# A change to a kernel

A Trainium2 kernel in raw Bass. Each change is traced through the code before it is run; then its result is given, and at the end why.

## The inputs

From the reference program:

~~~python
D_MODEL = 1024
BATCH = 1
SEQ = 128
DEPTH = 2
DEC_BATCH = 1
DEC_SEQ = 256
PAST_LEN = 128
GRID_W = 64
N_MIXERS = 2
N_A_LAYERS = (DEPTH + 1) // 2
N_B_LAYERS = DEPTH // 2
A_HEAD_DIM = 64
A_HEADS = D_MODEL // A_HEAD_DIM
A_KV_HEADS = 4
B_HEAD_DIM = 64
B_HEADS = D_MODEL // (2 * B_HEAD_DIM)
N_EXPERTS = 16
N_GROUPS = 4
EXPERTS_PER_GROUP = N_EXPERTS // N_GROUPS
TOP_K = 2
D_EXPERT = 512
N_MOD = 6
ROPE_THETA = 10000.0
Q_BLOCK = 128
EPS = 1e-6
kernel_name = 'hybrid_diffusion_gqa_diffattn_grouped_moe_step'
_drawn_inputs = setup_inputs
def setup_inputs(seed: int = 0) -> dict:
    key = jax.random.key(seed)
    ks = jax.random.split(key, 32)
    f32 = jnp.float32
    nrm = lambda k, shape, s: jax.random.normal(k, shape, f32) * s
    D = D_MODEL
    return {
        'x_prompt': nrm(ks[0], (BATCH, SEQ, D), 1.0),
        'x_sample': nrm(ks[1], (DEC_BATCH, DEC_SEQ, D), 1.0),
        'cache_k_a': nrm(ks[2], (DEC_BATCH, N_A_LAYERS, PAST_LEN, A_KV_HEADS, A_HEAD_DIM), 1.0),
        'cache_v_a': nrm(ks[3], (DEC_BATCH, N_A_LAYERS, PAST_LEN, A_KV_HEADS, A_HEAD_DIM), 1.0),
        'cache_k_b': nrm(ks[4], (DEC_BATCH, N_B_LAYERS, PAST_LEN, B_HEADS, 2, B_HEAD_DIM), 1.0),
        'cache_v_b': nrm(ks[5], (DEC_BATCH, N_B_LAYERS, PAST_LEN, B_HEADS, 2 * B_HEAD_DIM), 1.0),
        'c': nrm(ks[6], (DEC_BATCH, D), 1.0),
        'c_ctx': nrm(ks[7], (D,), 1.0),
        'w_mod': nrm(ks[8], (DEPTH, D, N_MOD * D), 0.5 * D ** -0.5),
        'b_mod': nrm(ks[9], (DEPTH, N_MOD * D), 0.02),
        'g_attn': 1.0 + nrm(ks[10], (DEPTH, D), 0.02),
        'g_ffn': 1.0 + nrm(ks[11], (DEPTH, D), 0.02),
        'w_qkv_a': nrm(ks[12], (N_A_LAYERS, D, (A_HEADS + 2 * A_KV_HEADS) * A_HEAD_DIM), D ** -0.5),
        'w_o_a': nrm(ks[13], (N_A_LAYERS, A_HEADS * A_HEAD_DIM, D), (A_HEADS * A_HEAD_DIM) ** -0.5),
        'g_q_a': 1.0 + nrm(ks[14], (N_A_LAYERS, A_HEAD_DIM), 0.02),
        'g_k_a': 1.0 + nrm(ks[15], (N_A_LAYERS, A_HEAD_DIM), 0.02),
        'w_qkv_b': nrm(ks[16], (N_B_LAYERS, D, 3 * D), D ** -0.5),
        'w_o_b': nrm(ks[17], (N_B_LAYERS, D, D), D ** -0.5),
        'lam_q1': nrm(ks[18], (N_B_LAYERS, B_HEAD_DIM), 0.1),
        'lam_k1': nrm(ks[19], (N_B_LAYERS, B_HEAD_DIM), 0.1),
        'lam_q2': nrm(ks[20], (N_B_LAYERS, B_HEAD_DIM), 0.1),
        'lam_k2': nrm(ks[21], (N_B_LAYERS, B_HEAD_DIM), 0.1),
        'g_sub_b': 1.0 + nrm(ks[22], (N_B_LAYERS, 2 * B_HEAD_DIM), 0.02),
        'w_router': nrm(ks[23], (D, N_EXPERTS), D ** -0.5),
        'b_router': nrm(ks[24], (N_EXPERTS,), 0.01),
        'w_gate': nrm(ks[25], (DEPTH, N_EXPERTS, D, D_EXPERT), D ** -0.5),
        'w_up': nrm(ks[26], (DEPTH, N_EXPERTS, D, D_EXPERT), D ** -0.5),
        'w_down': nrm(ks[27], (DEPTH, N_EXPERTS, D_EXPERT, D), D_EXPERT ** -0.5),
        'g_final': 1.0 + nrm(ks[28], (D,), 0.02),
    }
def setup_inputs(seed=0):
    import zlib
    import numpy as np
    out = dict(_drawn_inputs(seed))
    spreads = {}
    factors = {'g_attn': 2.943,
     'g_q_a': 8.0,
     'g_k_a': 3.014,
     'lam_q2': 2.893,
     'lam_k2': 2.685,
     'g_sub_b': 25.651,
     'g_final': 7.495,
     'cache_k_a': 8.0,
     'cache_v_a': 8.0,
     'cache_k_b': 8.0,
     'cache_v_b': 8.0}
    for name, (base, spread) in spreads.items():
        noise = np.random.default_rng([zlib.crc32(name.encode()), seed]).standard_normal(out[name].shape)
        drawn = base * np.exp(spread * noise) if base else spread * noise
        out[name] = __import__('jax').numpy.asarray(drawn.astype(out[name].dtype))
    for name, factor in factors.items():
        out[name] = (out[name] * factor).astype(out[name].dtype)
    return out
~~~

## The kernel

This version passes the check below. Parts that the changes do not touch are left out, as marked.

~~~python
from contextlib import ExitStack
import numpy as np
import concourse.bass as bass
from concourse import mybir
F32 = mybir.dt.float32
I32 = mybir.dt.int32
ALU = mybir.AluOpType
ACT = mybir.ActivationFunctionType
X = mybir.AxisListType.X
P = 128
D = 1024
NT = 3
KC = D // P
# ... lines 14 to 19 left out
TILES = E + XT
# ... lines 21 to 23 left out
NSLOT = 6
N_MOD = 6
C_ID, C_UP, C_ONE = 0, 128, 256
C_COS, C_SIN = 384, 512
C_HALF, C_REVE, C_REVG, C_THR = 640, 641, 657, 661
C_N = 666
# ... lines 30 to 53 left out
def hybrid_step_kernel(nc, t_):
    with ExitStack() as ctx:
        def sb(name, shape, dt=F32):
            return ctx.enter_context(nc.sbuf_tensor(name, shape, dt))
        sems = {}
        def S(name):
            if name not in sems:
                sems[name] = ctx.enter_context(nc.semaphore(name))
            return sems[name]
# ... lines 63 to 73 left out
        def at(name, l, n):
            if name.endswith("_more"):
                return tile_sem(name, l), n
            return S(name), n + (FIRST[name] if l == 1 else 0)
# ... lines 78 to 83 left out
        gate_bc = sb("gate_bc", [P, 2, D])
        cf = sb("cf", [P, C_N])
        ci = sb("ci", [P, 12 + 2 * TILES], I32)
        modsb = sb("modsb", [P, 12, P])
        cs = sb("cs", [P, KC, 32])
        cvec = sb("cvec", [P, 2, KC])
        gcol = sb("gcol", [P, 2, KC])
        colp = sb("colp", [P, 2, 2, KC])
        a1 = sb("a1", [P, 2, KC])
# ... lines 93 to 95 left out
        rope_qk = sb("rope_qk", [P, 2, 2, 2, 64])
        gsub = sb("gsub", [P, P])
        small = sb("small", [P, 16])
# ... lines 99 to 106 stand in the diff
        tick = sb("tick", [1, TILES])
        lst = sb("lst", [P, 2 * TILES], I32)
        gi = sb("gi", [P, 2 * TILES], I32)
        PS = ctx.enter_context(nc.psum_tensor("PS", [P, 8, 512], F32))
        ident = cf[:, C_ID:C_ID + P]
        upper = cf[:, C_UP:C_UP + P]
        ones = cf[:, C_ONE:C_ONE + P]
        W_R1, W_R2, W_R3, W_V, W_KT, W_P, W_SQ = 0, 3072, 6144, 9216, 13312, 17408, 18944
# ... lines 115 to 117 left out
        hT = r1.rearrange("p (k n) -> p k n", k=KC)
        qT = r1.rearrange("p (k n) -> p k n", k=KC)
        xn = r2.rearrange("p (t n) -> p t n", t=NT)
        q = xn
        k_ = r3.rearrange("p (t n) -> p t n", t=NT)
# ... lines 123 to 126 left out
        pr_ = work[:, W_P:W_P + 1536].rearrange("p (i m n) -> p i m n", i=2, m=2)
        gate_flat = gate_bc[:].rearrange("p a b -> p (a b)")
        ptt = gate_flat[:, 0:1536].rearrange("p (i m n) -> p i m n", i=2, m=2)
# ... lines 130 to 135 left out
        gbc = work[:, W_V:W_V + 1024]
        junk = [work[:, W_R2 + 1024 * t:W_R2 + 1024 * (t + 1)] for t in range(NT)]
        hTr = work[:, W_V + 1024:W_V + 3072].rearrange("p (i b n) -> p i b n", i=2, b=2)
        sbc = work[:, W_KT:W_KT + 4096].rearrange("p (v m n) -> p v m n", v=2, m=2)
# ... lines 140 to 143 left out
        sg = work[:, W_X + 2048:W_X + 2560].rearrange("p (b n) -> p b n", b=2)
        hE = work[:, W_X + 2560:W_X + 3072].rearrange("p (b n) -> p b n", b=2)
        hTt = work[:, W_X + 3072:W_X + 3584].rearrange("p (b c n) -> p b c n", b=2, c=2)
# ... lines 147 to 153 stand in the diff
            jobs, n = [], 0
            def add(kind, l, j):
                nonlocal n
                jobs.append((kind, l, j, n % NSLOT, n // NSLOT))
                n += 1
            for j in range(4):
                add("mod", 0, j)
            for j in range(3):
# ... lines 162 to 171 stand in the diff
        place = {}
        for kind, l, j, s, _u in jobs:
            place[(kind, l, j)] = (s, uses[s])
# ... lines 175 to 178 left out
        jobs_b = [("qkv", 1, j) for j in range(6)] + [("wo", 1, j) for j in range(2)]
        for n, (kind, l, j) in enumerate(jobs_b):
# ... lines 181 to 192 left out
        def _(sp):
            freed = [None] * NSLOT
            def load(kind, l, j):
# ... lines 196 to 200 left out
                sp.dma_start(ring[:, s, :].rearrange("p (k n) -> p k n", k=KC), chunk_src(src, j)).then_inc(w_ready[s], 16)
            def expert(l, e, par):
                for m, w in enumerate((t_["w_gate"], t_["w_up"], t_["w_down"])):
                    s = 3 * par + m
                    src = w[l, bass.ds(e, 1)]
# ... lines 206 to 210 left out
            def experts(l):
                for par in range(2):
                    for m, s, a in expert(l, par, par):
                        sp.wait_ge(*freed[s])
                        sp.dma_start(a["dst"], a["src"]).then_inc(w_ready[s], 16)
                with sp.Fori(1, E // 2) as i:
                    for par in range(2):
                        for m, s, a in expert(l, 2 * i + par, par):
                            sp.wait_ge(*at("gu_main" if m < 2 else "down_main", l, 2 * i + (par - 1)))
# ... lines 220 to 229 stand in the diff
        def _(pool):
            def bc(ap1d):
                return ap1d.partition_broadcast(P)
            pool.memset(cs[:], 0.0).then_inc(S("cs_zero"), 1)
            for l in range(2):
                pool.dma_start(mod_d[l], t_["b_mod"][l].partition_broadcast(2)).then_inc(S("mod_bias"), 32)
            pool.memset(work[:, W_R3:W_X], 0.0).then_inc(S("work_zero"), 1)
            for l in range(2):
                pool.dma_start(gcol[:, l, :], t_["g_attn"][l].rearrange("(p k) -> p k", k=KC)).then_inc(S("ld_par"), 16)
            pool.dma_start(gqk[:, 0, :], bc(t_["g_q_a"][0])).then_inc(S("ld_par"), 16)
            pool.dma_start(gqk[:, 1, :], bc(t_["g_k_a"][0])).then_inc(S("ld_par"), 16)
            pool.dma_start(gsub[:], bc(t_["g_sub_b"][0])).then_inc(S("ld_par"), 16)
            for i, n in enumerate(("lam_q1", "lam_k1", "lam_q2", "lam_k2")):
                pool.dma_start(lamv[:, i, :], bc(t_[n][0])).then_inc(S("ld_par"), 16)
            pool.dma_start(wr[:], t_["w_router"].rearrange("(p k) e -> p k e", k=KC)).then_inc(S("ld_par"), 16)
            pool.dma_start(br[:], bc(t_["b_router"])).then_inc(S("ld_par"), 16)
            pool.wait_ge(S("ld_const"), 32)
            for l in range(2):
                pool.dma_start(list_ds[l].rearrange("(p c) w -> p (c w)", p=CAP), ci[0:CAP, 12:]).then_inc(S("list_init"), 16)
            def mod_store(l, part):
                lo, hi = (0, 4) if part == 0 else (4, 12)
                pool.wait_ge(S("mod_bias"), 64)
                pool.wait_ge(*at("mod_sb", l, hi))
                for vec in range(2):
                    pool.dma_start(mod_d[l, vec].rearrange("(n g c) -> g n c", g=4, c=P)[:, lo:hi, :],
                                   modsb[vec:P:32, lo:hi, :], accum_op=ALU.add).then_inc(S("mod_stored"), 16)
            def mod_cols(l):
                pool.wait_ge(*at("mod_stored", l, 32 if l == 0 else 64))
                for vec in range(2):
                    pool.dma_start(colp[:, vec, :, :],
                                   mod_d[l, vec, 0:2 * D].rearrange("(m p k) -> p m k", m=2, k=KC)).then_inc(S("ld_cols"), 16)
            def row_bc(dst, l, vec, m, sem):
                pool.dma_start(dst, bc(mod_d[l, vec, m * D:(m + 1) * D])).then_inc(S(sem), 16)
# ... lines 263 to 269 left out
            def states(l):
                n = 256 if l == 0 else 1024
                pool.wait_ge(*at("qkv_copied", l, 9 if l == 0 else 18))
                pool.dma_start(t_[f"state_v{l}"], v[:, 0, 0:n]).then_inc(S("state_out"), 16)
                if l == 0:
                    pool.wait_ge(*at("qk_ready", 0, 1))
                pool.dma_start(t_[f"state_k{l}"], k_[:, 0, 0:n]).then_inc(S("state_out"), 16)
            def ffn_rows(l):
                pool.wait_ge(*at("o_done", l, 24))
                for vec in range(2):
                    row_bc(gate_bc[:, vec, :], l, vec, 2, "ld_gate_attn")
                pool.dma_start(gbc, bc(t_["g_ffn"][l])).then_inc(S("ld_rows"), 16)
                for vec in range(2):
# ... lines 283 to 289 stand in the diff
                pool.wait_ge(*at("rows_ready", l, 1))
                pool.wait_ge(S("list_init"), 32)
                for k in range(2 * NT):
                    pool.indirect_dma_start(list_ds[l], bass.IndirectOffsetOnAxis(ap=rti[:, k:k + 1], axis=0),
                                            ci[:, 2 * k:2 * k + 2], None).then_inc(S("listed"), 16)
# ... lines 295 to 331 left out
                    gathered(e - 2)
                gathered(E - 2)
# ... lines 334 to 339 stand in the diff
                pool.wait_ge(*at("tiles_done", l, 1))
                for_each_more(scatter, tile_sem("scattered_more", l))
                pool.wait_ge(*at("scattered", l, 16 * E))
                for t in range(NT):
                    pool.dma_start(yk[:, t::NT, :].rearrange("p k (h n) -> p k h n", h=2),
                                   y_ds[l].rearrange("(k t p h) n -> t p k h n", k=2, p=P, h=2)[t]).then_inc(S(f"ld_y{t}"), 16)
            mod_store(0, 0)
            mod_cols(0)
            cache(0)
# ... lines 349 to 358 stand in the diff
            cache(1)
            states(1)
            ffn_rows(1)
            moe_dmas(1)
            pool.dma_start(ubuf, bc(t_["g_final"])).then_inc(S("ld_gf"), 16)
            for t in range(NT):
                pool.wait_ge(S("y_ready"), t + 1)
                dst = t_["y_prompt"] if t == 0 else t_["y_sample"][P * (t - 1):P * t, :]
# ... lines 367 to 374 stand in the diff
            return slice(0, P) if t == 0 else slice(P, 4 * P)
        QK_BANK = (1, 3, 5, 6)
# ... lines 377 to 387 left out
        def _(pe):
# ... lines 389 to 393 left out
            def mod_slot(l, j):
                s = slot_ready("mod", l, j)
                if l == 0 and j == 0:
                    pe.wait_ge(S("cs_ready"), 1)
                if j or l:
                    pe.wait_ge(*at("mod_sb", l, j))
                for k in range(KC):
                    for g in range(4):
# ... lines 402 to 411 stand in the diff
            def project(l, kind, nslots, lhs, ready, then=None):
                for j in range(nslots):
                    s = slot_ready(kind, l, j)
                    for t in range(NT):
# ... lines 416 to 418 left out
                        else:
                            pe.wait_ge(*at(f"{kind}_copied", l, n - NT + 1))
                        for k in range(KC):
                            mm = pe.matmul(PS[:, 2 * t, :], lhs[:, k, P * t:P * (t + 1)], ring[:, s, 512 * k:512 * (k + 1)],
                                           start=(k == 0), stop=(k == KC - 1))
                        mm.then_inc(S(f"{kind}_done"), 1)
                        if then and j == nslots - 1 and t:
# ... lines 426 to 431 stand in the diff
            def qk_transposes(l):
                pe.wait_ge(*at("ld_cache", l, 32))
                for n, (what, b, a, cnt) in enumerate(qk_groups(l)):
# ... lines 435 to 442 left out
                    for c in range(cnt):
                        i = a + c
                        if what == "k":
                            src = kc[:, P * i:P * (i + 1)] if b == 3 else k_[:, b, P * i:P * (i + 1)]
                        else:
                            src = q[:, b, P * i:P * (i + 1)]
                        tr = pe.transpose(PS[:, QK_BANK[n % 4], P * c:P * (c + 1)], src, ident)
                    tr.then_inc(S("qk_turned"), 1)
            def scores(l, i):
                t, pr = steps[i]
                nk = P * len(blocks_of(t))
# ... lines 454 to 460 left out
                for m in range(2):
                    mm = pe.matmul(PS[:, 2 * (i % 2) + m, 0:nk], qT[64 * m:64 * m + 64, pr, P * t:P * (t + 1)],
                                   kT[64 * m:64 * m + 64, pr // 4 if l == 0 else pr, kcols(t)], start=True, stop=True)
                mm.then_inc(S("s_done"), 1)
# ... lines 465 to 477 stand in the diff
                bl = blocks_of(t)
                pe.wait_ge(*at("pT_act", l, i + 1))
                if l == 0:
                    pe.wait_ge(*at("pT_dve", l, i + 1))
                if i or l:
                    pe.wait_ge(*at("o_copied", l, i))
                for m in range(2 if l == 0 else 1):
                    for c, b in enumerate(bl):
                        if l == 0:
                            g = 2 * (pr // 4) + m
                            out, vals = PS[:, 6, 64 * m:64 * m + 64], v[:, b, 64 * g:64 * g + 64]
                        else:
                            out, vals = PS[:, 6, 0:P], v[:, b, P * pr:P * (pr + 1)]
                        mm = pe.matmul(out, ptt[:, i % 2, m, P * c:P * (c + 1)], vals, start=(c == 0), stop=(c == len(bl) - 1))
# ... lines 492 to 506 stand in the diff
                    pe.wait_ge(*(at("o_copied", 0, 8 * (t + 1)) if l == 0 else (S("o_ready"), t + 1)))
                    for c in range(4):
                        tr = pe.transpose(PS[:, g, P * c:P * (c + 1)], q[:, t, 4 * half + c::KC], ident)
                    tr.then_inc(S("o_turned"), 1)
# ... lines 511 to 515 left out
            def logits(l, t):
                pe.wait_ge(*at("h_ready", l, t + 1))
                B = (1, 3) if t % 2 == 0 else (5, 7)
# ... lines 519 to 521 left out
                for half in range(2):
# ... lines 523 to 525 left out
                    tr.then_inc(S("hr_turned"), 1)
# ... lines 527 to 541 left out
            def experts(l):
# ... lines 543 to 605 left out
                    expert(i, 0)
                    expert(i, 1)
# ... lines 608 to 631 stand in the diff
            chain = [0]
            def link(ins):
                chain[0] += 1
                ins.then_inc(S("dve_chain"), 1)
                dve.wait_ge(S("dve_chain"), chain[0])
            def done(ins, sem, n):
                sem = S(sem) if isinstance(sem, str) else sem
                ins.then_inc(sem, 1)
                dve.wait_ge(sem, n)
            roots = [0]
            def rstd(n, inv_n, o=0):
                roots[0] += 1
# ... lines 644 to 654 stand in the diff
                for vec in range(2):
# ... lines 656 to 670 stand in the diff
                    for t in range(2):
                        cos, sin = (cf[:, o + 64 * t:o + 64 * (t + 1)] for o in (C_COS, C_SIN))
# ... lines 673 to 676 left out
                        for f in range(2):
                            ins = dve.tensor_tensor(o4[:, :, f, :], s4[:, :, f, :], g4[:, :, 1 - f, :], ALU.mult)
# ... lines 679 to 719 left out
            def evac_group(l, n, what, b, a, cnt, copy):
                src = PS[:, QK_BANK[n % 4], 0:P * cnt].rearrange("p (c n) -> p c n", c=cnt)
                dst = (kT if what == "k" else qT)[:, a:a + cnt, P * b:P * (b + 1)]
# ... lines 723 to 728 left out
            def row_max(l, i):
                t, pr = steps[i]
                nk = P * len(blocks_of(t))
                dve.wait_ge(*at("s_done", l, i + 1))
                dve.tensor_reduce(nm[:, i % 2, :], PS[:, 2 * (i % 2):2 * (i % 2) + 2, 0:nk], X, ALU.max,
                                  negate=True).then_inc(S("nm_ready"), 1)
# ... lines 735 to 761 stand in the diff
            def sub_norm(t):
                dve.wait_ge(S("o_squared"), 8 * (t + 1))
                rstd(8, 1.0 / P, 8 * t)
                for h in range(8):
                    ins = dve.scalar_tensor_tensor(q[:, t, P * h:P * (h + 1)], q[:, t, P * h:P * (h + 1)],
                                                   rs[:, 8 * t + h:8 * t + h + 1], gsub[:], ALU.mult, ALU.mult)
# ... lines 768 to 780 stand in the diff
                dve.wait_ge(*at("state_out", l, 32))
                for g in range(0, 6, 2):
                    dve.wait_ge(*at("o_turned", l, g + 1))
                    dve.tensor_copy(oT[:, 0:4, P * (g // 2):P * (g // 2 + 1)],
# ... lines 785 to 794 stand in the diff
                        done(dve.tensor_tensor(tmp2[:, 0:512], PS[:, 2 * t, :], gate_bc[:, min(t, 1), 512 * j:512 * (j + 1)],
                                               ALU.mult), *at("wo_copied", l, n + 1))
# ... lines 797 to 800 left out
            def norm_ffn(l, t):
                dve.wait_ge(*at("sq_ffn", l, t + 1))
                rstd(1, 1.0 / D, t)
                vec = min(t, 1)
# ... lines 805 to 893 left out
            def experts(l):
# ... lines 895 to 934 left out
                take_x(0, 512)
                with dve.Fori(0, E - 2) as e:
# ... lines 937 to 955 stand in the diff
                link(dve.tensor_reduce(small[:, i:i + 1], lamv[:, 2 * i, :], X, ALU.add))
            dve.tensor_scalar(gsub[:], gsub[:], 1.0 - lam0, None, ALU.mult).then_inc(S("lam_dots"), 1)
# ... lines 958 to 963 left out
            attention(0)
            oT_even(0)
# ... lines 966 to 975 stand in the diff
            oT_even(1)
# ... lines 977 to 1002 stand in the diff
                act.wait_ge(S("a1_ready" if l == 0 else "a1_ready_b"), 1)
                for g in range(1, 6, 2):
                    t = g // 2
                    vec = min(t, 1)
                    act.wait_ge(*at("xn_turned", l, g + 1))
                    for c in range(4):
                        ins = act.activation(hT[:, 4 + c, P * t:P * (t + 1)], PS[:, g, P * c:P * (c + 1)], ACT.Identity,
                                             scale=a1[:, vec, 4 + c:5 + c], bias=colp[:, vec, 0, 4 + c:5 + c])
                    ins.then_inc(S("hT_act"), 1)
            def take_qkv(l, js):
                for j in js:
                    for t in range(NT):
                        act.wait_ge(*at("qkv_done", l, NT * j + t + 1))
                        src = PS[:, 2 * t, :]
# ... lines 1017 to 1028 left out
                        ins.then_inc(S("qkv_copied"), 1)
            def square_heads(name, src, nh, o, copied):
                act.wait_ge(S("qkv_copied"), copied)
                for t in range(NT):
                    n = nh * 64
                    act.activation(sqb[:, o + n * t:o + n * (t + 1)], src[:, t, 0:n], ACT.Square).then_inc(S(name), 1)
            def qk_odd(l):
                for n, (what, b, a, cnt) in enumerate(qk_groups(l)):
                    if n % 2 == 1:
                        act.wait_ge(*at("qk_turned", l, n + 1))
                        src = PS[:, QK_BANK[n % 4], 0:P * cnt].rearrange("p (c n) -> p c n", c=cnt)
                        act.copy((kT if what == "k" else qT)[:, a:a + cnt, P * b:P * (b + 1)], src).then_inc(S("qkT_act"), 1)
            def exps(l, i):
                t, pr = steps[i]
                nk = P * len(blocks_of(t))
# ... lines 1044 to 1053 stand in the diff
                nk = P * len(blocks_of(t))
                m = 1 if l == 0 else 0
# ... lines 1056 to 1062 stand in the diff
                if i >= 2:
                    act.wait_ge(S("o_squared"), i - 1)
                act.activation(sqo[:, i % 2, :], q[:, t, P * pr:P * (pr + 1)], ACT.Square,
                               accum_out=ss[:, 8 * t + pr:8 * t + pr + 1]).then_inc(S("o_squared"), 1)
# ... lines 1067 to 1085 stand in the diff
                act.wait_ge(*at("state_out", l, 32))
                for g in range(1, 6, 2):
                    act.wait_ge(*at("o_turned", l, g + 1))
                    act.copy(oT[:, 4:8, P * (g // 2):P * (g // 2 + 1)],
                             PS[:, g, :].rearrange("p (c n) -> p c n", c=4)).then_inc(S("oT_act"), 1)
            def route(l):
                for t in range(NT):
                    act.wait_ge(*at("x_attn", l, NT + t + 1))
                    act.activation(junk[t], x[:, t, :], ACT.Square, accum_out=ss[:, t:t + 1]).then_inc(S("sq_ffn"), 1)
# ... lines 1095 to 1098 left out
                    act.copy(hTr[:, t % 2, 1, :], PS[:, 3 if t % 2 == 0 else 7, :]).then_inc(S("hr_act"), 1)
                act.wait_ge(*at("lg_ready", l, 1))
                act.activation(R(48, 48), R(48, 48), ACT.Sigmoid).then_inc(S("sig_ready"), 1)
            def experts(l):
# ... lines 1103 to 1128 left out
                        take_y(0, (e - 1) * 512, e)
                expert(0, first=True)
                with act.Fori(1, E) as e:
# ... lines 1132 to 1159 stand in the diff
                    root(48)
# ... lines 1161 to 1180 stand in the diff
_OUTS = [("y_prompt", (128, 1024)), ("y_sample", (256, 1024)), ("state_k0", (128, 256)), ("state_v0", (128, 256)),
         ("state_k1", (128, 1024)), ("state_v1", (128, 1024))]
def kernel(**inputs):
# ... lines 1184 to 1187 left out
    cf, ci = shape_constants()
# ... lines 1189 to 1198 left out
~~~

## The check

Each version is built for the chip and then run in the instruction-level simulator with its race detector on. The run must end, and the outputs must be finite and agree with the reference within bounds. A version can fail by a data race, a semaphore race, a deadlock, NaN or inf, wrong values, a read of memory that it has not written, or a refusal by the build. The simulator fills memory that was never written with NaN and refuses most reads of bytes that still belong to an earlier tile. The race detector takes semaphore waits and drains, with what follows from them, as order. Queue order serves between TensorE's matmuls and transposes, except in the row-tile case below; on another engine it does not order a compute instruction's write after an earlier compute instruction's read, whatever the distance. It also counts as data races, when nothing orders them, two engines on one PSUM bank and 32-partition quadrant, reads included; two matmuls from different row tiles of one tiling mode into one bank and quadrant; and two Pool instructions in which different Q7 cores both read or both write the same 16 partitions, the cores being counted from each operand's start partition. A wait on an engine's compute instruction covers its earlier compute instructions. Most reads of SBUF or PSUM bytes last written under another tensor's name are refused, padding included.

## Change 1, to the kernel above

~~~diff
--- before.py
+++ after.py
@@ -99,8 +99,8 @@
         ss = sb("ss", [P, 64])
         rs = sb("rs", [P, 64])
         nm = sb("nm", [P, 2, 2])
-        sm = sb("sm", [P, 2, 2])
-        rsm = sb("rsm", [P, 2, 2])
+        sm = sb("sm", [P, 4, 2])
+        rsm = sb("rsm", [P, 4, 2])
         work = sb("work", [P, 19456])
         rti = sb("rti", [P, 6], I32)
         nxi = sb("nxi", [P, E + 1], I32)
@@ -147,7 +147,7 @@
         yk = work[:, 0:6144].rearrange("p (j n) -> p j n", j=6)
         ubuf = work[:, 6144:7168]
         assert W_X + 3584 <= 19456
-        rt = modsb[:].rearrange("p a b -> p (a b)")
+        rt = work[:, W_V + 3072:W_V + 4096]
         def R(a, n):
             return rt[:, a:a + n]
         def plan():
@@ -162,10 +162,12 @@
                 add("qkv", 0, j)
             for j in range(4, 12):
                 add("mod", 0, j)
-            for j in range(12):
+            for j in range(6):
                 add("mod", 1, j)
             for j in range(2):
                 add("wo", 0, j)
+            for j in range(6, 12):
+                add("mod", 1, j)
             return jobs, n
         jobs, _ = plan()
         uses = [0] * NSLOT
@@ -220,10 +222,20 @@
                             sp.dma_start(a["dst"], a["src"]).then_inc(w_ready[s], 16)
                 for s in range(NSLOT):
                     freed[s] = at("gu_main" if s % 3 < 2 else "down_main", l, E - 1 + s // 3)
-            for kind, l, j, _s, _u in jobs:
+            sp.dma_start(cvec[:, 0, :], t_["c_ctx"].rearrange("(p k) -> p k", k=KC)).then_inc(S("ld_c"), 16)
+            sp.dma_start(cvec[:, 1, :], t_["c"][0].rearrange("(p k) -> p k", k=KC)).then_inc(S("ld_c"), 16)
+            sp.dma_start(x[:, 0, :], t_["x_prompt"][0]).then_inc(S("ld_x"), 16)
+            sp.dma_start(x[:, 1:3, :], t_["x_sample"][0].rearrange("(t p) n -> p t n", p=P)).then_inc(S("ld_x"), 16)
+            sp.dma_start(cf[:], t_["consts"]).then_inc(S("ld_const"), 16)
+            sp.dma_start(ci[:], t_["iconsts"]).then_inc(S("ld_const"), 16)
+            for n, (kind, l, j, _s, _u) in enumerate(jobs):
+                if n == NSLOT:
+                    sp.wait_ge(S("ld_cols"), 32)
                 load(kind, l, j)
             experts(0)
-            for kind, l, j in jobs_b:
+            for n, (kind, l, j) in enumerate(jobs_b):
+                if n == 2:
+                    sp.wait_ge(S("ld_y2"), 16)
                 load(kind, l, j)
             experts(1)
         @block.gpsimd
@@ -283,7 +295,6 @@
                     row_bc(sbc[:, vec, 0, :], l, vec, 3, "ld_rows")
                     row_bc(sbc[:, vec, 1, :], l, vec, 4, "ld_rows")
             def moe_dmas(l):
-                pool.wait_ge(*at("mod_stored", 1, 64))
                 for t in range(NT):
                     pool.wait_ge(*at("h_ready", l, t + 1))
                     pool.dma_start(h_ds[l].rearrange("(t p h) n -> t p (h n)", t=NT, h=2)[t], hperm[:, t, :]).then_inc(S("h_stored"), 16)
@@ -334,6 +345,11 @@
                 gathered(E - 1)
                 for vec in range(2):
                     row_bc(gate_bc[:, vec, :], l, vec, 5, "ld_gate_ffn")
+                if l == 0:
+                    mod_store(1, 1)
+                    pool.wait_ge(*at("hT_act", 0, 3))
+                    pool.wait_ge(*at("hT_dve", 0, 3))
+                    mod_cols(1)
                 for e in range(E):
                     pool.wait_ge(*at("y_main", l, e + 2))
                     scatter(e, S("scattered"))
@@ -349,10 +365,7 @@
             mod_store(0, 1)
             states(0)
             mod_store(1, 0)
-            mod_store(1, 1)
-            pool.wait_ge(*at("hT_act", 0, 3))
-            pool.wait_ge(*at("hT_dve", 0, 3))
-            mod_cols(1)
+            pool.wait_ge(*at("mod_stored", 0, 64))
             ffn_rows(0)
             moe_dmas(0)
             pool.wait_ge(*at("x_moe", 0, 3))
@@ -367,8 +380,13 @@
                 pool.dma_start(dst, yk[:, t, :]).then_inc(S("y_out"), 16)
             pool.wait_ge(S("y_out"), 16 * NT)
         steps = [(t, pr) for t in range(NT) for pr in range(8)]
-        MOD1_AT = (2, 5, 8, 10, 12, 14, 16, 18, 20, 22, 24, 25)
-        SUB_AT = (11, 19, 25)
+        MOD_BEFORE = [(0, 4), (0, 5), (0, 6)]
+        MOD_WITHIN = {i: slot for i, slot in zip((0, 2, 4, 6, 8, 10, 12, 14, 16, 19, 22),
+                                                 [(0, j) for j in range(7, 12)] + [(1, j) for j in range(6)])}
+        MOD_AFTER = [(1, j) for j in range(6, 12)]
+        SUB_AT = (11, 19, 26)
+        def pT_bank(l, i, m):
+            return 4 + m if l == 0 else 4 + i % 2
         def blocks_of(t):
             return [0] if t == 0 else [1, 2, 3]
         def kcols(t):
@@ -402,10 +420,10 @@
                         mm = pe.matmul(PS[32 * g:32 * g + 32, 7, 0:P], cs[:, k, :],
                                        ring[:, s, 512 * k + P * g:512 * k + P * (g + 1)], start=(k == 0), stop=(k == KC - 1))
                 mm.then_inc(S("mod_ps"), 1)
-            def norm_transposes(l):
-                for g in range(6):
-                    t, half = g // 2, g % 2
-                    pe.wait_ge(*at("xn_ready", l, t + 1))
+            def norm_transposes(l, t):
+                pe.wait_ge(*at("xn_ready", l, t + 1))
+                for half in range(2):
+                    g = 2 * t + half
                     for c in range(4):
                         tr = pe.transpose(PS[:, g, P * c:P * (c + 1)], xn[:, t, 4 * half + c::KC], ident)
                     tr.then_inc(S("xn_turned"), 1)
@@ -426,6 +444,9 @@
                             then(t - 1)
             def hT_ready(l):
                 def f(t):
+                    if l == 1:
+                        for u in ((0, 1), (2,), ())[t]:
+                            norm_transposes(1, u)
                     pe.wait_ge(*at("hT_dve", l, t + 1))
                     pe.wait_ge(*at("hT_act", l, t + 1))
                 return f
@@ -465,13 +486,14 @@
             def turn_p(l, i):
                 t, pr = steps[i]
                 pe.wait_ge(*(at("p_ready", 0, i + 1) if l == 0 else (S("a_ready"), i + 1)))
-                if i or l:
+                if l == 0 and i:
                     pe.wait_ge(*at("pT_act", l, i))
-                if i and l == 0:
                     pe.wait_ge(*at("pT_dve", l, i))
+                elif l:
+                    pe.wait_ge(*at("pT_act", l, max(i - 1, 0)))
                 for m in range(2 if l == 0 else 1):
                     for c in range(len(blocks_of(t))):
-                        tr = pe.transpose(PS[:, 4 + m, P * c:P * (c + 1)], pr_[:, i % 2, m, P * c:P * (c + 1)], ident)
+                        tr = pe.transpose(PS[:, pT_bank(l, i, m), P * c:P * (c + 1)], pr_[:, i % 2, m, P * c:P * (c + 1)], ident)
                 tr.then_inc(S("p_turned"), 1)
             def times_v(l, i):
                 t, pr = steps[i]
@@ -492,15 +514,15 @@
                 mm.then_inc(S("o_done"), 1)
             def attention(l):
                 n = len(steps)
-                for i in range(n + 2):
+                for i in range(n + 3):
+                    if 2 <= i < n + 2:
+                        turn_p(l, i - 2)
                     if i < n:
                         scores(l, i)
-                    if l == 0 and i in MOD1_AT:
-                        mod_slot(1, MOD1_AT.index(i))
-                    if 1 <= i <= n:
-                        turn_p(l, i - 1)
-                    if i >= 2:
-                        times_v(l, i - 2)
+                    if l == 0 and i in MOD_WITHIN:
+                        mod_slot(*MOD_WITHIN[i])
+                    if i >= 3:
+                        times_v(l, i - 3)
             def o_transposes(l):
                 for g in range(6):
                     t, half = g // 2, g % 2
@@ -608,24 +630,28 @@
                 expert(E // 2 - 1, 0)
                 expert(E // 2 - 1, 1, last=True)
                 down(0, E // 2 - 1, 1, E)
-            pe.wait_ge(S("ld_const"), 32)
             for l in range(2):
                 if l == 0:
                     mod_slot(0, 0)
-                norm_transposes(l)
-                if l == 0:
-                    for j in range(1, 4):
-                        mod_slot(0, j)
+                    mod_slot(0, 1)
+                    pe.wait_ge(S("ld_const"), 32)
+                    for t in range(NT):
+                        norm_transposes(0, t)
+                    mod_slot(0, 2)
+                    mod_slot(0, 3)
                 project(l, "qkv", 3 if l == 0 else 6, hT, hT_ready(l))
                 if l == 0:
-                    for j in range(4, 12):
-                        mod_slot(0, j)
+                    for slot in MOD_BEFORE:
+                        mod_slot(*slot)
                 qk_transposes(l)
                 attention(l)
                 o_transposes(l)
                 project(l, "wo", 2, oT, oT_ready(l), lambda t, l=l: logits(l, t))
                 logits(l, 2)
                 ranks(l)
+                if l == 0:
+                    for slot in MOD_AFTER:
+                        mod_slot(*slot)
                 experts(l)
         @block.vector
         def _(dve):
@@ -644,11 +670,10 @@
                 dve.tensor_scalar(rs[:, o:o + n], ss[:, o:o + n], inv_n, EPS, ALU.mult, ALU.add).then_inc(S("var_ready"), 1)
                 dve.wait_ge(S("std_ready"), roots[0])
                 link(dve.reciprocal(rs[:, o:o + n], rs[:, o:o + n]))
-            def norm_attn(l):
-                dve.wait_ge(*at("sq_attn", l, NT))
-                rstd(NT, 1.0 / D)
-                for t in range(NT):
-                    dve.tensor_scalar(xn[:, t, :], x[:, t, :], rs[:, t:t + 1], None, ALU.mult).then_inc(S("xn_ready"), 1)
+            def norm_attn(l, t):
+                dve.wait_ge(*at("sq_attn", l, t + 1))
+                rstd(1, 1.0 / D, t)
+                dve.tensor_scalar(xn[:, t, :], x[:, t, :], rs[:, t:t + 1], None, ALU.mult).then_inc(S("xn_ready"), 1)
             def cols(l):
                 dve.wait_ge(*at("ld_cols", l, 32))
                 dve.wait_ge(S("ld_par"), 16 * 11)
@@ -656,15 +681,13 @@
                     ins = dve.scalar_tensor_tensor(a1[:, vec, :], colp[:, vec, 1, :], 1.0, gcol[:, l, :], ALU.add, ALU.mult)
                 ins.then_inc(S("a1_ready" if l == 0 else "a1_ready_b"), 1)
                 dve.wait_ge(S("a1_ready" if l == 0 else "a1_ready_b"), 1)
-            def hT_even(l):
-                for g in range(0, 6, 2):
-                    t = g // 2
-                    vec = min(t, 1)
-                    dve.wait_ge(*at("xn_turned", l, g + 1))
-                    for c in range(4):
-                        ins = dve.tensor_scalar(hT[:, c, P * t:P * (t + 1)], PS[:, g, P * c:P * (c + 1)],
-                                                a1[:, vec, c:c + 1], colp[:, vec, 0, c:c + 1], ALU.mult, ALU.add)
-                    ins.then_inc(S("hT_dve"), 1)
+            def hT_even(l, t):
+                vec = min(t, 1)
+                dve.wait_ge(*at("xn_turned", l, 2 * t + 1))
+                for c in range(4):
+                    ins = dve.tensor_scalar(hT[:, c, P * t:P * (t + 1)], PS[:, 2 * t, P * c:P * (c + 1)],
+                                            a1[:, vec, c:c + 1], colp[:, vec, 0, c:c + 1], ALU.mult, ALU.add)
+                ins.then_inc(S("hT_dve"), 1)
             def rope_tables():
                 link(dve.tensor_scalar(gqk[:, 0, :], gqk[:, 0, :], 0.125, None, ALU.mult))
                 for w in range(2):
@@ -735,27 +758,33 @@
             def after_exp(l, i):
                 t, pr = steps[i]
                 nk = P * len(blocks_of(t))
+                r = rsm[:, i % 4, :]
                 dve.wait_ge(*at("p_ready", l, i + 1))
-                if l == 0 and i >= 2:
-                    dve.wait_ge(S("o_copied"), i - 1)
-                link(dve.reciprocal(rsm[:, i % 2, :], sm[:, i % 2, :]))
                 if l == 0:
-                    dve.wait_ge(*at("p_turned", l, i + 1))
-                    if i >= 2:
-                        dve.wait_ge(*at("o_done", l, i - 1))
-                    dve.tensor_copy(ptt[:, i % 2, 0, 0:nk], PS[:, 4, 0:nk]).then_inc(S("pT_dve"), 1)
-                else:
-                    dve.tensor_tensor(rsm[:, i % 2, 1:2], rsm[:, i % 2, 1:2], small[:, 4:5], ALU.mult)
-                    link(dve.tensor_scalar(pr_[:, i % 2, 0, 0:nk], pr_[:, i % 2, 0, 0:nk], rsm[:, i % 2, 0:1], None, ALU.mult))
-                    dve.scalar_tensor_tensor(pr_[:, i % 2, 0, 0:nk], pr_[:, i % 2, 1, 0:nk], rsm[:, i % 2, 1:2],
-                                             pr_[:, i % 2, 0, 0:nk], ALU.mult, ALU.add).then_inc(S("a_ready"), 1)
+                    if i >= 4:
+                        dve.wait_ge(S("o_copied"), i - 3)
+                    dve.reciprocal(r, sm[:, i % 4, :]).then_inc(S("rsm_ready"), 1)
+                    return
+                link(dve.reciprocal(r, sm[:, i % 4, :]))
+                dve.tensor_tensor(r[:, 1:2], r[:, 1:2], small[:, 4:5], ALU.mult)
+                link(dve.tensor_scalar(pr_[:, i % 2, 0, 0:nk], pr_[:, i % 2, 0, 0:nk], r[:, 0:1], None, ALU.mult))
+                dve.scalar_tensor_tensor(pr_[:, i % 2, 0, 0:nk], pr_[:, i % 2, 1, 0:nk], r[:, 1:2],
+                                         pr_[:, i % 2, 0, 0:nk], ALU.mult, ALU.add).then_inc(S("a_ready"), 1)
+            def take_pT(i):
+                t, pr = steps[i]
+                nk = P * len(blocks_of(t))
+                dve.wait_ge(*at("p_turned", 0, i + 1))
+                if i >= 2:
+                    dve.wait_ge(*at("o_done", 0, i - 1))
+                dve.tensor_copy(ptt[:, i % 2, 0, 0:nk], PS[:, 4, 0:nk]).then_inc(S("pT_dve"), 1)
             def take_o(l, i):
                 t, pr = steps[i]
                 dve.wait_ge(*at("o_done", l, i + 1))
                 if l == 0:
                     dst = q[:, t, :].rearrange("p (m f d) -> p m f d", m=2, f=2)[:, pr // 4, :, 64 * (pr % 4):64 * (pr % 4) + 64]
                     src = PS[:, 6, 0:P].rearrange("p (f d) -> p f d", f=2)
-                    dve.tensor_tensor(dst, src, rsm[:, i % 2, :].unsqueeze(2).to_broadcast([P, 2, 64]),
+                    dve.wait_ge(S("rsm_ready"), i + 1)
+                    dve.tensor_tensor(dst, src, rsm[:, i % 4, :].unsqueeze(2).to_broadcast([P, 2, 64]),
                                       ALU.mult).then_inc(S("o_copied"), 1)
                 else:
                     dve.tensor_copy(q[:, t, P * pr:P * (pr + 1)], PS[:, 6, 0:P]).then_inc(S("o_copied"), 1)
@@ -768,13 +797,15 @@
                 done(ins, "o_ready", t + 1)
             def attention(l):
                 n = len(steps)
-                for i in range(n + 2):
+                for i in range(n + 3):
+                    if l == 0 and 2 <= i < n + 2:
+                        take_pT(i - 2)
                     if i < n:
                         row_max(l, i)
                     if 1 <= i <= n:
                         after_exp(l, i - 1)
-                    if i >= 2:
-                        take_o(l, i - 2)
+                    if i >= 3:
+                        take_o(l, i - 3)
                     if l == 1 and i in SUB_AT:
                         sub_norm(SUB_AT.index(i))
             def oT_even(l):
@@ -785,10 +816,12 @@
                                     PS[:, g, :].rearrange("p (c n) -> p c n", c=4)).then_inc(S("oT_dve"), 1)
             def attn_to_ffn(l):
                 dve.wait_ge(*at("ld_gate_attn", l, 32))
-                dve.wait_ge(*at("ld_rows", l, 80))
-                for vec in range(2):
-                    link(dve.scalar_tensor_tensor(sbc[:, vec, 1, :], sbc[:, vec, 1, :], 1.0, gbc, ALU.add, ALU.mult))
                 for j in range(2):
+                    if j == 1:
+                        dve.wait_ge(*at("ld_rows", l, 80))
+                        for vec in range(2):
+                            ins = dve.scalar_tensor_tensor(sbc[:, vec, 1, :], sbc[:, vec, 1, :], 1.0, gbc, ALU.add, ALU.mult)
+                        link(ins)
                     for t in range(NT):
                         n = NT * j + t
                         dve.wait_ge(*at("wo_done", l, n + 1))
@@ -937,19 +970,23 @@
                     expert(e)
                 expert(E - 2, 1)
                 expert(E - 1, 0)
-            def combine(l):
-                dve.wait_ge(*at("ld_gate_ffn", l, 32))
-                for t in range(NT):
-                    dve.wait_ge(*at("y_scaled", l, t + 1))
-                    link(dve.scalar_tensor_tensor(yk[:, t, :], yk[:, NT + t, :], small[:, 11 + t:12 + t], yk[:, t, :], ALU.mult, ALU.add))
-                    link(dve.tensor_tensor(yk[:, t, :], yk[:, t, :], gate_bc[:, min(t, 1), :], ALU.mult))
-                    done(dve.tensor_tensor(x[:, t, :], x[:, t, :], yk[:, t, :], ALU.add), *at("x_moe", l, t + 1))
+            def combine(l, t):
+                dve.wait_ge(*at("y_scaled", l, t + 1))
+                link(dve.scalar_tensor_tensor(yk[:, t, :], yk[:, NT + t, :], small[:, 11 + t:12 + t], yk[:, t, :], ALU.mult, ALU.add))
+                link(dve.tensor_tensor(yk[:, t, :], yk[:, t, :], gate_bc[:, min(t, 1), :], ALU.mult))
+                done(dve.tensor_tensor(x[:, t, :], x[:, t, :], yk[:, t, :], ALU.add), *at("x_moe", l, t + 1))
+            def last_norm(t):
+                dve.wait_ge(S("sq_final"), t + 1)
+                rstd(1, 1.0 / D, t)
+                dve.scalar_tensor_tensor(yk[:, t, :], x[:, t, :], rs[:, t:t + 1], ubuf, ALU.mult, ALU.mult).then_inc(S("y_ready"), 1)
             dve.memset(small[:], 0.0).then_inc(S("small_zero"), 1)
             dve.wait_ge(S("small_zero"), 1)
             dve.wait_ge(S("ld_x"), 32)
-            norm_attn(0)
+            for t in range(NT):
+                norm_attn(0, t)
             cols(0)
-            hT_even(0)
+            for t in range(NT):
+                hT_even(0, t)
             lam0 = 0.8 - 0.6 * float(np.exp(-0.3))
             for i in range(2):
                 link(dve.tensor_tensor(lamv[:, 2 * i, :], lamv[:, 2 * i, :], lamv[:, 2 * i + 1, :], ALU.mult))
@@ -966,10 +1003,15 @@
             attn_to_ffn(0)
             route(0)
             experts(0)
-            combine(0)
-            norm_attn(1)
             cols(1)
-            hT_even(1)
+            dve.wait_ge(*at("ld_gate_ffn", 0, 32))
+            for t in range(NT + 2):
+                if t < NT:
+                    combine(0, t)
+                if 1 <= t <= NT:
+                    norm_attn(1, t - 1)
+                if t >= 2:
+                    hT_even(1, t - 2)
             qk_norm_rope(1)
             qk_even(1)
             attention(1)
@@ -977,26 +1019,29 @@
             attn_to_ffn(1)
             route(1)
             experts(1)
-            combine(1)
-            dve.wait_ge(S("sq_final"), NT)
-            rstd(NT, 1.0 / D)
+            dve.wait_ge(*at("ld_gate_ffn", 1, 32))
             dve.wait_ge(S("ld_gf"), 16)
-            for t in range(NT):
-                dve.scalar_tensor_tensor(yk[:, t, :], x[:, t, :], rs[:, t:t + 1], ubuf, ALU.mult, ALU.mult).then_inc(S("y_ready"), 1)
+            for t in range(NT + 1):
+                if t < NT:
+                    combine(1, t)
+                if t >= 1:
+                    last_norm(t - 1)
         @block.scalar
         def _(act):
-            def squares(tag, dst, before):
-                for t in range(NT):
-                    act.wait_ge(*before(t))
-                    act.activation(dst(t), x[:, t, :], ACT.Square, accum_out=ss[:, t:t + 1]).then_inc(S(f"sq_{tag}"), 1)
+            def square(tag, dst, t):
+                act.activation(dst, x[:, t, :], ACT.Square, accum_out=ss[:, t:t + 1]).then_inc(S(f"sq_{tag}"), 1)
+                root(1, t)
+            def scale_y(l, t):
+                act.wait_ge(*at(f"ld_y{t}", l, 16))
+                act.activation(yk[:, t, :], yk[:, t, :], ACT.Identity, scale=small[:, 8 + t:9 + t]).then_inc(S("y_scaled"), 1)
             roots = [0]
             def root(n, o=0):
                 roots[0] += 1
                 act.wait_ge(S("var_ready"), roots[0])
                 act.activation(rs[:, o:o + n], rs[:, o:o + n], ACT.Sqrt).then_inc(S("std_ready"), 1)
             def take_mod(l, j):
-                if l == 1 and j == 0:
-                    act.wait_ge(S("mod_stored"), 64)
+                if l == 1 and j in (0, 4):
+                    act.wait_ge(S("mod_stored"), 32 if j == 0 else 64)
                 act.wait_ge(*at("mod_ps", l, j + 1))
                 act.copy(modsb[:, j, :], PS[:, 7, 0:P]).then_inc(S("mod_sb"), 1)
             def hT_odd(l):
@@ -1044,10 +1089,11 @@
                 act.wait_ge(*at("nm_ready", l, i + 1))
                 if i >= 2:
                     act.wait_ge(*at("p_turned", l, i - 1))
-                    act.wait_ge(*(at("pT_dve", 0, i - 1) if l == 0 else (S("a_ready"), i - 1)))
+                if i >= 4 and l == 0:
+                    act.wait_ge(S("rsm_ready"), i - 3)
                 for m in range(2):
                     ins = act.activation(pr_[:, i % 2, m, 0:nk], PS[:, 2 * (i % 2) + m, 0:nk], ACT.Exp,
-                                         bias=nm[:, i % 2, m:m + 1], accum_out=sm[:, i % 2, m:m + 1])
+                                         bias=nm[:, i % 2, m:m + 1], accum_out=sm[:, i % 4, m:m + 1])
                 ins.then_inc(S("p_ready"), 1)
             def take_pT(l, i):
                 t, pr = steps[i]
@@ -1056,7 +1102,7 @@
                 act.wait_ge(*at("p_turned", l, i + 1))
                 if i >= 2:
                     act.wait_ge(*at("o_done", l, i - 1))
-                act.copy(ptt[:, i % 2, m, 0:nk], PS[:, 4 + m, 0:nk]).then_inc(S("pT_act"), 1)
+                act.copy(ptt[:, i % 2, m, 0:nk], PS[:, pT_bank(l, i, m), 0:nk]).then_inc(S("pT_act"), 1)
             def square_o(i):
                 t, pr = steps[i]
                 act.wait_ge(*at("o_copied", 1, i + 1))
@@ -1067,19 +1113,19 @@
             def attention(l):
                 n = len(steps)
                 squared = 0
-                for i in range(n + 2):
+                for i in range(n + 3):
+                    if 2 <= i < n + 2:
+                        take_pT(l, i - 2)
                     if i < n:
                         exps(l, i)
-                    if l == 0 and i in MOD1_AT:
-                        take_mod(1, MOD1_AT.index(i))
-                    if 1 <= i <= n:
-                        take_pT(l, i - 1)
+                    if l == 0 and i in MOD_WITHIN:
+                        take_mod(*MOD_WITHIN[i])
                     if l == 1 and i in SUB_AT:
                         while squared < 8 * (SUB_AT.index(i) + 1):
                             square_o(squared)
                             squared += 1
                         root(8, 8 * SUB_AT.index(i))
-                    elif l == 1 and i >= 3 and squared < i - 2:
+                    elif l == 1 and i >= 4 and squared < i - 3:
                         square_o(squared)
                         squared += 1
             def oT_odd(l):
@@ -1132,28 +1178,19 @@
                     expert(e)
                 take_y(0, (E - 1) * 512, E)
                 act.copy(ss[0:1, 22:23], cf[0:1, 0:1]).then_inc(S("tiles_done"), 1)
-            act.dma_start(cvec[:, 0, :], t_["c_ctx"].rearrange("(p k) -> p k", k=KC)).then_inc(S("ld_c"), 16)
-            act.dma_start(cvec[:, 1, :], t_["c"][0].rearrange("(p k) -> p k", k=KC)).then_inc(S("ld_c"), 16)
-            act.dma_start(x[:, 0, :], t_["x_prompt"][0]).then_inc(S("ld_x"), 16)
-            act.dma_start(x[:, 1:3, :], t_["x_sample"][0].rearrange("(t p) n -> p t n", p=P)).then_inc(S("ld_x"), 16)
-            act.dma_start(cf[:], t_["consts"]).then_inc(S("ld_const"), 16)
-            act.dma_start(ci[:], t_["iconsts"]).then_inc(S("ld_const"), 16)
             act.wait_ge(S("ld_c"), 32)
             act.wait_ge(S("cs_zero"), 1)
             act.activation(cs[:, :, 0:2], cvec[:].rearrange("p v k -> p k v"), ACT.Silu).then_inc(S("cs_ready"), 1)
             act.wait_ge(S("work_zero"), 1)
-            squares("attn", lambda t: k_[:, t, :], lambda t: (S("ld_x"), 32))
-            root(NT)
+            act.wait_ge(S("ld_x"), 32)
+            for t in range(NT):
+                square("attn", k_[:, t, :], t)
             for j in range(4):
                 take_mod(0, j)
             hT_odd(0)
             act.wait_ge(S("lam_dots"), 1)
             act.activation(small[:, 2:4], small[:, 0:2], ACT.Exp).then_inc(S("lam_exp"), 1)
             for l in range(2):
-                if l == 1:
-                    squares("attn", lambda t: k_[:, t, :], lambda t: at("x_moe", 0, NT))
-                    root(NT)
-                    hT_odd(1)
                 if l == 0:
                     take_qkv(0, (0, 1))
                     square_heads("q_squared", q, 16, 0, 6)
@@ -1161,20 +1198,27 @@
                     take_qkv(0, (2,))
                     square_heads("k_squared", k_, 4, 3072, 9)
                     root(12)
-                    for j in range(4, 12):
-                        take_mod(0, j)
+                    for slot in MOD_BEFORE:
+                        take_mod(*slot)
                 else:
                     take_qkv(1, range(6))
                 qk_odd(l)
                 attention(l)
                 oT_odd(l)
                 route(l)
+                if l == 0:
+                    for slot in MOD_AFTER:
+                        take_mod(*slot)
                 experts(l)
-                for t in range(NT):
-                    act.wait_ge(*at(f"ld_y{t}", l, 16))
-                    act.activation(yk[:, t, :], yk[:, t, :], ACT.Identity, scale=small[:, 8 + t:9 + t]).then_inc(S("y_scaled"), 1)
-            squares("final", lambda t: yk[:, 3 + t, :], lambda t: at("x_moe", 1, t + 1))
-            root(NT)
+                for t in range(NT + 1):
+                    if t < NT:
+                        scale_y(l, t)
+                    if t >= 1:
+                        act.wait_ge(*at("x_moe", l, t))
+                        square("attn" if l == 0 else "final", k_[:, t - 1, :] if l == 0 else yk[:, 2 + t, :], t - 1)
+                if l == 0:
+                    act.wait_ge(*at("x_moe", 0, NT))
+                    hT_odd(1)
 _INS = ['x_prompt', 'x_sample', 'cache_k_a', 'cache_v_a', 'cache_k_b', 'cache_v_b', 'c', 'c_ctx', 'w_mod', 'b_mod',
         'g_attn', 'g_ffn', 'w_qkv_a', 'w_o_a', 'g_q_a', 'g_k_a', 'w_qkv_b', 'w_o_b', 'lam_q1', 'lam_k1', 'lam_q2',
         'lam_k2', 'g_sub_b', 'w_router', 'b_router', 'w_gate', 'w_up', 'w_down', 'g_final']
~~~

### Trace

1. Hunks in order.
- `sm`, `rsm` grow to four slots.
- `rt` moves from `modsb` to `work[:, W_V+3072:W_V+4096]`.
- `plan` puts mod(1,6..11) after wo.
- SP takes over the cvec, x, cf and ci loads, with waits on `ld_cols` at job 6 and on `ld_y2` at the third layer 1 job.
- `moe_dmas` loses a `mod_stored` wait. mod_store(1,1) and mod_cols(1) move into it, and a wait for `mod_stored` 64 comes before ffn_rows(0).
- Mod slots are spread before, within and after attention(0), through bank 7.
- `norm_transposes` becomes per tile (banks 2t, 2t+1).
- `turn_p` lags scores by 2 and `times_v` by 3. Layer 1 alternates banks 4 and 5.
- DVE norm, combine, hT and final norm become per tile. `rsm_ready` is new.
- ACT: `square`, `scale_y`; `take_mod` waits 32 at (1,0) and 64 at (1,4); `exps` waits change.

2. SP loads. Is job 6's wait on `ld_cols` 32 a cycle? mod_cols(0) needs `mod_stored` 32, hence `mod_sb` 4, hence mod(0,0..3), which are jobs 0 to 3. None sits behind the wait. The `ld_y2` wait comes after experts(0) on SP, and moe_dmas(0) needs no qkv(1) slot. Both are satisfiable. Job order (mod0 0-3, qkv 3, mod0 4-11, mod1 0-5, wo, mod1 6-11) equals PE's use order.

3. Attention slots, layer 0. exps(4) writes `sm[:, 0]`, last read by reciprocal(0); it waits `rsm_ready` 1. after_exp(4) writes `rsm[:, 0]`, last read by take_o(0); it waits `o_copied` 1. take_o(i) waits `rsm_ready` i+1. In the last trips, take_o(23) runs at i=26 and waits `rsm_ready` 24. `pr_[i%2]` is read in layer 0 only by turn_p, so `p_turned` i-1 at exps(i) covers step i-2.

4. Layer 1 slots. exps(i) waits `p_turned` i-1; PE turned that step after `a_ready` i-1, so the DVE reads of `pr_`, `sm` and `rsm` from step i-2 and earlier are over. turn_p(2) into bank 4 waits for layer 1 `pT_act` 1, the copy of step 0. turn_p(3) into bank 5 waits for 2. The banks are guarded.

5. Deadlock in the skewed loop? At trip i, PE turn_p(i-2) needs exps and after_exp of trip i-1. exps(i) needs turn_p(i-2), placed ahead of scores(i). take_pT(i-2) needs o_done i-3, issued by PE at trip i-1. No edge points to a later trip. The waits of `scores` at lines 454 to 460 are left out.

6. Per-tile boundary between layers. `yk` is work 0:6144, `hT` 0:3072, `xn` 3072:6144. norm_attn(1,0) writes `xn[0]`, which is yk[3], read by combine(0) and closed by its `link`. hT_even(1,0) covers pieces of 0:1536 (yk[0], yk[1]) and comes after combine(2). ACT's hT_odd covers 1536:3072 and waits `x_moe` 3. PE's f(0) turns tiles 0 and 1, needing `xn_ready` 1 and 2; f(1) turns tile 2 into banks 4 and 5. DVE's hT_even(1,2) waits for it at trip 4, after hT_even(1,1), which PE's f(1) also needs. No cycle appears. Root counts pair one `rstd` with one `root` in the same order.

7. Final norm: square t-1 writes yk[2+t], whose reader combine(t-1) is covered by `x_moe`. last_norm writes yk[t-1] after the same combine's `done`. It closes.

8. `rt` at work 12288:13312 lies beyond `gbc` and `hTr` (9216:12288) and below W_KT = 13312. The old `v` block 3 there was read by times_v, finished before routing. The views on lines 140 to 143 are left out, so nothing more can be said.

9. `modsb` and `mod_stored`. Each mod_store issues two DMAs of +16: (0,0) brings the total to 32, (0,1) to 64, (1,0) to 96, (1,1) to 128. Before the change, take_mod(1,0) waited 64, so `mod_sb` 16, which mod_store(1,0) awaits, could come only after (0,1) had landed. Now the line is `act.wait_ge(S("mod_stored"), 32 if j == 0 else 64)`.

10. Trips by hand: take_mod(0,11) is at i=8, giving `mod_sb` 12; Pool may issue mod_store(0,1). take_mod(1,0..3) run at i=10, 12, 14, 16, with only 32 awaited. `mod_sb` reaches 16, so Pool may issue mod_store(1,0). take_mod(1,4), at i=19, waits 64.

11. Does anything put the completion of (0,1) before the issue of (1,0)? Pool runs `mod_store(0, 1)`, `states(0)`, `mod_store(1, 0)`. states(0) waits `qkv_copied` 9 and `qk_ready`; mod_store(1,0) waits `mod_bias` 64 and `mod_sb` 16. None is a `mod_stored` 64. PE's mod_slot(1,j) waits weights and `mod_sb`. ACT's attention waits concern other semaphores. So four DMAs can be in flight on one semaphore, which stands at 32.

12. The wait for 64 can then be met by one DMA of (0,1) plus one of (1,0), or by partial engine increments. The Trainium skill's DMA page says DMAs through one queue do not complete in order, and that two DMAs in flight sharing a semaphore can let a wait pass early. Pool queue order gives no cover.

13. Consequence: take_mod(1,4) writes `modsb[:, 4, :]` while (0,1) may still be reading `modsb[..., 4:12]`. Pool's new `pool.wait_ge(*at("mod_stored", 0, 64))` has the same ambiguity, and row broadcasts from `mod_d[0]` rest on it. The actual timing probably leaves (0,1) finished, so the values would likely be right, but the order does not follow from the waits.

14. mod_store(1,1) and `mod_cols(1)`: the 128 wait is the full total, which is unambiguous, and `colp` is protected by the hT waits. cols(1) overwrites `a1` after those too. Bank 7 for MOD_AFTER follows the logits' copies, which the logits matmuls need; the banks of ranks and experts are on lines left out.

15. Forecast: the new attention slots and tile pipeline close. The lowered wait at take_mod(1,0) leaves increments of mod_store(0,1) and mod_store(1,0) unordered against a wait for 64. That ambiguity holds on every schedule, while the overwrite of `modsb` is its consequence and only possible. A semaphore race is expected first.

Verdict before the run: it fails with a semaphore race (chance of passing: 17 in 100).

### Result

The version failed with a semaphore race.

~~~text
SemaphoreRace: Pool (I-267) waits for semaphore $122 mod_stored >= 64, which can be met by Pool (I-256) (incremented it to 48), Pool (I-257) (incremented it to 64) and also by Pool (I-264) (incremented it to 80), Pool (I-265) (incremented it to 96): on hardware the wait may pass after either.
~~~

## Trying a fix

Steps 9 to 13 found this. I-256 and I-257, to 48 and 64, are `mod_store(0, 1)`; I-264 and I-265, to 80 and 96, are `mod_store(1, 0)`. I-267 is Pool's wait from step 13. Put before `mod_store(1, 0)`, that wait also orders ACT's wait for 64.

~~~diff
--- before.py
+++ after.py
@@ -365,6 +365,6 @@
             mod_store(0, 1)
             states(0)
+            pool.wait_ge(*at("mod_stored", 0, 64))
             mod_store(1, 0)
-            pool.wait_ge(*at("mod_stored", 0, 64))
             ffn_rows(0)
             moe_dmas(0)
~~~

Pool now issues the increments to 80 and 96 after its own wait for 64, hence after the increments which that wait and the one in `take_mod(1, 4)` count. No cycle appears: `mod_store(0, 1)` needs `mod_sb` 12, reached at trip 8, before ACT waits for 64 at trip 19. The wait for 32 is ordered by `mod_cols(0)`. Left-out bank 7 users and work views could hide a second fault, but a pass is likelier. Chance of passing: 72 in 100.

The patched version passed the check.

The run confirms that the reported race is gone and that no second fault shows under this check; the patched version was not run on a chip. The patch cures the fault with one moved line and keeps the change's lowered wait in `take_mod`. It gives up only the overlap of the DMAs of `mod_store(0, 1)` with those of `mod_store(1, 0)`. The forecast's doubt about bank 7 and the work views rested on left-out lines.

## Why change 1 failed

A wait for a count on a shared semaphore is safe against a further increment if that increment is ordered after the wait, or after the increments that the wait counted. The message reports that the increments to 80 and 96 can also meet Pool's wait for 64: nothing orders them after that wait or after the increments to 48 and 64. The Trainium skill's DMA page warns that two DMAs in flight on one semaphore can let such a wait pass early. Formerly the wait for 64 at take_mod(1,0) gave that order. On a chip the result could be wrong: `ffn_rows(0)` could broadcast rows of `mod_d[0]` whose accumulation has not landed (not run).

The trace in hindsight. The forecast was right. Steps 10 to 12 decided it, and step 13 named the Pool wait that the message reports. One detail in step 5 is false: "turn_p(i-2) needs exps and after_exp of trip i-1". The exps of step i-2 runs at trip i-2, and of these two layer 0 awaits only the exps, by `p_ready`; after_exp(i-2), at trip i-1, matters in layer 1 alone. Its no-cycle conclusion is unaffected. Steps 5, 8 and 14 leave points open on left-out lines. The patched version's pass settles the doubts under this check. The first consequence in step 13, the overwrite of `modsb`, is closed in the patched version too, since ACT's wait for 64 now counts both DMAs of `mod_store(0, 1)`.

To carry over. When a wait on a semaphore shared by several DMAs is lowered, moved or removed, check for each wait on that semaphore that every increment it does not count, here those of `mod_store(1, 0)`, is ordered after that wait or after the increments that it counts.
